# A change to a kernel

A Trainium2 kernel in raw Bass. Each change is traced through the code before it is run; then its result is given, and at the end why.

## The inputs

From the reference program:

~~~python
D_MODEL = 1024
BATCH = 1
SEQ = 512
DEPTH = 2
MEM_LEN = 256
N_MIXERS = 2
N_A = (DEPTH + N_MIXERS - 1) // N_MIXERS
N_B = DEPTH // N_MIXERS
ROPE_THETA = 10000.0
NORM_EPS = 1e-6
DA_HEADS = D_MODEL // 128
DA_QK_DIM = 64
DA_V_DIM = 2 * DA_QK_DIM
DA_Q_BLOCK = 128
DB_PAIRS = ((128, 1), (512, 4), (2048, 16))
DB_SLOTS = 8
DB_HEAD_DIM = 128
DB_Q_BLOCK = 64
XA_HEADS = 4
XA_HEAD_DIM = D_MODEL // XA_HEADS
D_FF = 4 * D_MODEL
kernel_name = 'hybrid_diff_dilated_encoder'
_drawn_inputs = setup_inputs
def setup_inputs(seed: int = 0) -> dict:
    key = jax.random.key(seed)
    ks = jax.random.split(key, 24)
    def gain(k, shape):
        return 1.0 + 0.05 * jax.random.normal(k, shape, jnp.float32)
    def weight(k, shape, fan_in):
        return jax.random.normal(k, shape, jnp.float32) * (fan_in ** -0.5)
    D = D_MODEL
    da_w = DA_HEADS * DA_V_DIM
    db_w = len(DB_PAIRS) * DB_SLOTS * DB_HEAD_DIM
    xa_w = XA_HEADS * XA_HEAD_DIM
    x = jax.random.normal(ks[0], (BATCH, SEQ, D), jnp.float32)
    mem = jax.random.normal(ks[1], (BATCH, MEM_LEN, D), jnp.float32)
    positions = (jnp.arange(SEQ, dtype=jnp.int32)[None, :]
                 + jax.random.randint(ks[2], (BATCH, 1), 0, 1024, dtype=jnp.int32))
    return {
        'x': x,
        'mem': mem,
        'positions': positions,
        'mix_pre_g': gain(ks[3], (DEPTH, D)),
        'mix_post_g': gain(ks[4], (DEPTH, D)),
        'da_w_qkv': weight(ks[5], (N_A, D, 3 * da_w), D),
        'da_lambda': 0.1 * jax.random.normal(ks[6], (N_A, 4, DA_QK_DIM), jnp.float32),
        'da_subln_g': gain(ks[7], (N_A, DA_V_DIM)),
        'da_w_o': weight(ks[8], (N_A, da_w, D), da_w),
        'db_w_qkv': weight(ks[9], (N_B, D, 3 * db_w), D),
        'db_w_o': weight(ks[10], (N_B, DB_SLOTS * DB_HEAD_DIM, D), DB_SLOTS * DB_HEAD_DIM),
        'xa_pre_g': gain(ks[11], (DEPTH, D)),
        'mem_g': gain(ks[12], (DEPTH, D)),
        'xa_wq': weight(ks[13], (DEPTH, D, xa_w), D),
        'xa_wkv': weight(ks[14], (DEPTH, D, 2 * xa_w), D),
        'xa_wo': weight(ks[15], (DEPTH, xa_w, D), xa_w),
        'xa_post_g': gain(ks[16], (DEPTH, D)),
        'ffn_pre_g': gain(ks[17], (DEPTH, D)),
        'w_up': weight(ks[18], (DEPTH, D, D_FF), D),
        'w_down': weight(ks[19], (DEPTH, D_FF, D), D_FF),
        'ffn_post_g': gain(ks[20], (DEPTH, D)),
    }
def setup_inputs(seed=0):
    import zlib
    import numpy as np
    out = dict(_drawn_inputs(seed))
    spreads = {}
    factors = {}
    for name, (base, spread) in spreads.items():
        noise = np.random.default_rng([zlib.crc32(name.encode()), seed]).standard_normal(out[name].shape)
        drawn = base * np.exp(spread * noise) if base else spread * noise
        out[name] = __import__('jax').numpy.asarray(drawn.astype(out[name].dtype))
    for name, factor in factors.items():
        out[name] = (out[name] * factor).astype(out[name].dtype)
    return out
~~~

## The kernel

This version passes the check below. Parts that the changes do not touch are left out, as marked.

~~~python
import math
from contextlib import ExitStack
import numpy as np
import concourse.bass as bass
from concourse import mybir
D = 1024
S = 512
MEM = 256
P = 128
KT = D // P
NB = 512
EPS = 1e-6
# ... lines 13 to 15 left out
GROUPS, DB_DH = 3, 128
HALF = 4
DIL = 4
RADIUS = 64
XA_HEADS, XA_DH = 4, 256
XB = XA_DH // P
FF = 4 * D
CHUNKS = FF // D
# ... lines 24 to 48 left out
UNITS, TOTAL_UNITS = numbered(
    ["qkv0", "o0", "kv0", "xq0", "xo0", "ff0", "qkv1a", "qkv1b", "o1", "kv1", "xq1", "xo1", "ff1"],
    [6, 2, 4, 2, 2, 2 * CHUNKS + 2, 3 * GROUPS, 3 * GROUPS, 2, 4, 2, 2, 2 * CHUNKS + 2])
SPLIT_NAMES = ["pre0", "o0", "mem0", "xpre0", "xo0", "fpre0", "ff0", "pre1", "o1", "mem1", "xpre1", "xo1",
               "fpre1", "ff1"]
SPLITS, _ = numbered(SPLIT_NAMES, [KT * CHUNKS if n.startswith("ff") else KT for n in SPLIT_NAMES])
STAGED_NAMES = [n for n in SPLIT_NAMES if n[:2] in ("me", "ff")]
STAGED, _ = numbered(STAGED_NAMES, [KT * CHUNKS if n.startswith("ff") else KT for n in STAGED_NAMES])
STAT_NAMES = ["pre0", "mem0", "mix0", "xpre0", "xa0", "fpre0", "ff0",
              "pre1", "mix1", "xpre1", "xa1", "fpre1", "ff1"]
STATS, _ = numbered(STAT_NAMES, [1] * len(STAT_NAMES))
# ... lines 60 to 92 left out
    before = sum(POOLED[n] - 1 for n in STAT_NAMES[:STATS[name]] if (n in SUMMED_BY_DVE) == (name in SUMMED_BY_DVE))
# ... lines 94 to 96 left out
def banks_out(u, m, ii=0, nb=4):
    return ii * 4 + (4 * (u // 2) + (m + 1) * (4 // nb))
# ... lines 99 to 106 left out
def build(nc, x, mem, positions, gains, consts, lam, subln_g, da_w_qkv, da_w_o, db_w_qkv, db_w_o,
# ... lines 108 to 114 left out
    with ExitStack() as ctx:
        def sb(name, shape, dt=f32, scope=ctx):
            return scope.enter_context(nc.sbuf_tensor(name, shape, dt))
        def sem(name):
            return ctx.enter_context(nc.semaphore(name))
# ... lines 120 to 130 left out
        stage = sb("stage", [P, 2, S])
# ... lines 132 to 142 left out
        rstd_mem = sb("rstd_mem", [P, MEM])
        rstd_cols = sb("rstd_cols", [P, 2 * DIL])
        small = sb("small", [P, 2, 8])
        with ExitStack() as scope:
            e_sb = sb("e_sb", [P, 3, 1024], scope=scope)
            pT_sb = sb("pT_sb", [P, 2, S], scope=scope)
        with ExitStack() as scope:
            el_sb = sb("el_sb", [P, 3, S], scope=scope)
            near_sb = sb("near_sb", [P, 2, 2 * P], scope=scope)
# ... lines 152 to 158 stand in the diff
            k0 = sb("k0", [P, DA_HEADS, S], scope=scope)
            v0 = sb("v0", [P, S // P, D], scope=scope)
        with ExitStack() as scope:
            q1 = sb("q1", [P, GROUPS, HALF, S], scope=scope)
# ... lines 163 to 175 stand in the diff
            t_hi = sb("t_hi", [P, 4, HALF, S // 2], f32r, scope=scope)
            t_lo = sb("t_lo", [P, 4, HALF, S // 2], f32r, scope=scope)
            angles_sb = sb("angles_sb", [P, 4, S], scope=scope)
        ps = ctx.enter_context(nc.psum_tensor("ps", [P, 8, NB], f32))
# ... lines 180 to 182 left out
        def mixed_temp(b, n):
            row, at = sums_at[b % 2][n]
            return row[:, at:at + QUARTER].rearrange("p (t c) -> p t c", t=HALF)
# ... lines 186 to 207 left out
        bank_done = sem("bank_done")
        bank_out = [sem("bank_out0"), sem("bank_out1")]
# ... lines 210 to 238 left out
        first_read = sem("first_read")
        product_joined = sem("product_joined")
        hidden_relu = sem("hidden_relu")
        folded_base = sem("folded_base")
# ... lines 243 to 248 stand in the diff
        sub_ln = sem("sub_ln")
        sub_rstd = sem("sub_rstd")
        sub_y = sem("sub_y")
        cols_done = sem("cols_done")
# ... lines 253 to 267 left out
        class Attention:
            def __init__(self, name, heads, blocks, dilated=False, narrow=False, first_bank=0):
                self.heads, self.steps, self.blocks = heads, S // P, blocks
                self.first_bank, self.turned_bank = first_bank, 4 - first_bank
                self.narrow = narrow
                self.dilated = dilated
# ... lines 274 to 280 stand in the diff
                self.probs = sem(name + "_probs")
                self.mid = sem(name + "_mid")
# ... lines 283 to 288 stand in the diff
                return ps[:, self.turned_bank + n % 2, b * P:(b + 1) * P]
            def turned_all(self, n):
                return ps[:, self.turned_bank + n % 2, 0:self.blocks * P]
            def score_bank(self, t):
                return self.first_bank + 2 * (t % 2)
            def out_bank(self, h):
                return self.turned_bank + 2 + h % 2
            def narrow_scores(self, t):
                return ps[:, t % 2, 0:MEM]
            def cross_bank(self, k):
                return (6 if k // XB % 2 else 2) + k % XB
# ... lines 300 to 305 stand in the diff
        def wait_loaded(engine, k):
            for n, (first, end) in enumerate(X_LOADS):
                if first <= k < end:
                    engine.wait_ge(x_loaded[n], 16)
        def half_bank(u, m, n):
# ... lines 311 to 319 left out
        def _(sp):
# ... lines 321 to 355 left out
            def after_attention(layer, att):
# ... lines 357 to 359 left out
                if layer == 1:
                    sp.wait_ge(att.weighed, att.n)
# ... lines 362 to 406 left out
        def _(pool):
# ... lines 408 to 424 left out
            def build_masks():
                steps = 0
# ... lines 427 to 548 left out
        def _(act):
# ... lines 550 to 606 left out
            def unit(u, bank=None, ii=0, nb=4, between=None, done=2,
                     second=2, tables_of=None, first_steps=None, after=None, next_block=None):
                for j in range(2):
                    if 2 + j >= done:
                        heads_of(4 * u + 2 + j, ii, mixed=after)
                    if between:
                        between(j)
                for m in range(5):
                    if m == 0 and next_block is not None:
                        for i in range(PRODUCTS - 1):
                            mixed_head(next_block, i, ii, after_unit=u)
                    elif m == 0 and u + 1 < TOTAL_UNITS:
                        heads_of(4 * u + 4, ii)
                    if m == 0 and tables_of is not None:
                        sines(tables_of)
                    if m == second and next_block is None and u + 1 < TOTAL_UNITS:
                        heads_of(4 * u + 5, ii)
                    if m == 4 and next_block is not None:
                        mixed_head(next_block, PRODUCTS - 1, ii, after_unit=u)
                    if first_steps and m < first_steps[2]:
                        attention(first_steps[0], first_steps[1], m)
                    if bank and m < nb:
                        bank(m)
                    if between and m in (1, 3):
                        between(2 + m // 2)
            def copies(u, dst, nb=4, width=NB, scale=None, squares_at=None, between=None, second=2, first_steps=None):
# ... lines 633 to 640 left out
            def root(name, dst=rstd):
                n, width = STATS[name], dst.shape[-1]
                act.wait_ge(stat_done, n + 1)
                nc.scalar.activation(dst[:, :], ps[:, stat_bank(name), 0:width], ACT.Ln,
                                     bias=eps[:, 0:1], scale=1.0 / D).then_inc(ln_done, 1)
                act.wait_ge(ln_done, n + 1)
                nc.scalar.activation(dst[:, :], dst[:, :], ACT.Exp, scale=-0.5).then_inc(rstd_ready, 1)
# ... lines 648 to 658 left out
            def root_front(name):
                b = BOUNDARIES[name]
                act.wait_ge(stat_front, b + 1)
                nc.scalar.activation(rstd[:, FRONT], half_stat(name, 0), ACT.Ln,
                                     bias=eps[:, 0:1], scale=1.0 / D).then_inc(ln_front, 1)
                act.wait_ge(ln_front, b + 1)
                nc.scalar.activation(rstd[:, FRONT], rstd[:, FRONT], ACT.Exp, scale=-0.5).then_inc(rstd_front, 1)
            def root_back(name):
                n = STATS[name]
                act.wait_ge(stat_done, n + 1)
                nc.scalar.activation(rstd[:, BACK], half_stat(name, 1), ACT.Ln,
                                     bias=eps[:, 0:1], scale=1.0 / D).then_inc(ln_done, 1)
# ... lines 671 to 701 left out
            def copy_columns(first_unit, n):
                act.wait_ge(cols_done, n)
                nc.scalar.activation(rstd_cols[:, :], ps[:, 4 * (first_unit % 2), 0:2 * DIL],
                                     ACT.Copy).then_inc(cols_read, 1)
                act.wait_ge(cols_read, n)
            def sines(layer):
                source = angles_sb if layer else y_sb
                act.wait_ge(angles, 2 * layer + 1)
                s = C_SIGN1 if layer else C_SIGN0
                nc.scalar.activation(sin_sb[:, 0, :], source[:, 2, :], ACT.Sin, scale=cst[:, s:s + 1]).then_inc(tables, 1)
                act.wait_ge(angles, 2 * layer + 2)
                nc.scalar.activation(cos_sb[:, 0, :], source[:, 3, :], ACT.Sin).then_inc(tables, 1)
                nc.scalar.preload_act_table_set("natural_log_exp_and_others")
            def attention(a, exp, started, *events):
                for t in range(started, a.n + max(e[0] for e in events) + 1 if events else started + 1):
                    if t < a.n:
                        act.wait_ge(a.taken, t + 1)
                        if t > a.lag:
                            act.wait_ge(a.turned, t - a.lag)
                        exp(a, t)
# ... lines 722 to 731 stand in the diff
                    for after, event in events:
                        h, off = divmod(t - after, a.steps)
                        if off == 0 and 1 <= h <= a.heads:
                            event(a, h - 1)
            def turned_dilated(a, n):
                bank = a.turned_all(n)
                nc.scalar.activation(near_sb[:, n % 2, :], bank[:, 0:2 * P], ACT.Copy).then_inc(a.pT, 1)
                h, t = divmod(n, a.steps)
                for g in range(2):
                    nc.scalar.activation(tile_of(far_sb[:, h % 2, g, :], t), tile_columns(bank[:, (2 + g) * P:(3 + g) * P], t),
                                         ACT.Copy).then_inc(a.pT, 1)
# ... lines 743 to 751 left out
            def exp_cross(a, t):
# ... lines 753 to 764 left out
            def dilated_to_y(a, h):
                act.wait_ge(a.weighed, a.steps * (h + 1))
                nc.scalar.activation(by_token(y_sb[:, h, :]), by_column(ps[:, a.out_bank(h), :]),
                                     ACT.Copy).then_inc(a.o_out, 1)
            def dilated_split(a, h):
                act.wait_ge(a.weighed, a.steps * (h + 1))
                nc.scalar.activation(by_token(act_hi[:, HALF + h, :]), by_column(ps[:, a.out_bank(h), :]),
                                     ACT.Copy).then_inc(hi_ready, 1)
            def first_half_split(k):
                def event(a, h):
                    if h == 0:
                        act.wait_ge(att_l[0].o_out, k + 1)
                        nc.scalar.activation(act_hi[:, k, :], y_sb[:, k, :], ACT.Copy).then_inc(hi_ready, 1)
                return event
            def diff_out(a, h):
                act.wait_ge(a.weighed, a.steps * (h + 1))
                if h >= 2:
                    act.wait_ge(sub_stat, h - 1)
                nc.scalar.activation(stage[:, h % 2, :], ps[:, att_d.out_bank(h), :], ACT.Square).then_inc(sub_sq, 1)
                nc.scalar.activation(y_sb[:, h, :], ps[:, att_d.out_bank(h), :], ACT.Copy).then_inc(a.o_out, 1)
# ... lines 785 to 826 left out
            for n in range(2):
                copies(u + 4 + n, lambda m, n=n: v0[:, m, n * NB:(n + 1) * NB],
                       scale=lambda m: rstd_cols[:, m:m + 1], first_steps=(att_d, exp_diff, 2) if n == 1 else None,
                       between=memory_root if n == 1 else None)
            attention(att_d, exp_diff, 2, (2, diff_out), (5, diff_root), (7, diff_head))
            for layer in range(2):
                if layer == 1:
                    for h in range(2):
# ... lines 835 to 844 left out
                        for g in range(GROUPS):
                            copies(u + g, lambda m, g=g: v1[:, g, m, :],
                                   scale=lambda m, g=g: rstd_cols[:, m + (DIL if g else 0):][:, 0:1],
                                   first_steps=(att_l[h], exp_dilated, 2) if g == GROUPS - 1 else None)
# ... lines 849 to 868 left out
                for n in range(4):
                    def between(j, n=n):
                        if 4 * n + j == FIRST_PLANNED - 1:
                            root(f"mix{layer}")
                        planned(4 * n + j)
                    if n < 2:
                        copies(u + n, lambda m, n=n: xv[:, m, n * NB:(n + 1) * NB], nb=2, between=between)
                    else:
                        copies(u + n, lambda m, n=n: xk[:, 4 * (n - 2) + m, :], width=MEM, between=between)
                u = UNITS[f"xq{layer}"]
                def last_planned(j):
                    if j < 2:
# ... lines 881 to 888 stand in the diff
                v = u + 1
                def square_front(k):
                    act.wait_ge(front_done, 4 * BOUNDARIES[f"xa{layer}"] + (k - 4 | 1) + 1)
                    nc.scalar.activation(sq[:, k, FRONT], half_bank(v, k - 4, 0),
                                         ACT.Square).then_inc(sq_front, 1)
                def square_back(k):
                    act.wait_ge(bank_done, 4 * v + (k - 4 | 1) + 1)
# ... lines 896 to 901 left out
                def squares_of(up, c):
                    def bank(m):
                        n = 4 * up + m
                        act.wait_ge(bank_out[(u + up) % 2], banks_out(u + up, m, c * 2))
                        act.wait_ge(hi_ready, c * KT + (split + n - 1))
                        act.wait_ge(lo_ready, c * KT + (split + n - 1))
                        nc.scalar.activation(stage[:, n % 2, :], half[:, n % 2, :], ACT.Square).then_inc(staged, 1)
                        act.wait_ge(staged, c * KT + (first + n + 1))
                        nc.scalar.activation(ff_hi[:, n, :], stage[:, n % 2, :], ACT.Copy).then_inc(hi_ready, 1)
# ... lines 911 to 915 left out
                def folded_inputs(j):
                    if j == 1:
                        act.wait_ge(bank_done, 4 * (u + 1) + 4)
                        act.wait_ge(folded_base, KT * (layer + 1))
                        for rows, cols in INPUT_QUARTERS:
                            nc.scalar.activation(act_hi[:, rows, cols], sq[:, rows, cols], ACT.Copy).then_inc(folded_hi, 1)
                def folded_sums(j):
                    if j == 1:
                        for n, (rows, cols) in enumerate(SUM_QUARTERS):
                            act.wait_ge(folded_sum, 4 * layer + n + 1)
                            nc.scalar.activation(t_hi[:, n], sq[:, rows, cols], ACT.Copy).then_inc(folded_hi, 1)
# ... lines 927 to 946 left out
                for j in range(2):
                    heads_of(4 * v + 2 + j)
                    for k in (2 * j, 2 * j + 1):
                        act.wait_ge(bank_out[(v - 1) % 2], banks_out(v - 1, k))
# ... lines 951 to 960 left out
        def _(dve):
            steps = 0
# ... lines 963 to 1014 left out
            def unit(u, bank=None, ii=0, between=None, done=2, ahead=2, second=2, first_steps=None, next_block=None):
                for j in range(2):
                    if 2 + j >= done:
                        rests_of(4 * u + 2 + j, ii)
                    if between:
                        between(j)
                for m in range(5):
                    if m == 0 and next_block is not None:
                        for i in range(PRODUCTS - 1):
                            mixed_rest(next_block, i, ii)
                    elif m == 0 and u + 1 < TOTAL_UNITS:
                        rests_of(4 * u + 4, ii)
                    if m == 0 and first_steps:
                        first_steps()
                    if m == second and next_block is None and u + 1 < TOTAL_UNITS:
                        rests_of(4 * u + 5, ii)
                    if (m == 3 and ahead == 3) or (m == 2 and ahead == 4):
                        rests_of(4 * u + 6, ii)
                    if m == 3 and ahead == 4:
                        rests_of(4 * u + 7, ii)
                    if bank and m < 4:
                        bank(m)
                    if between and m in (1, 3):
                        between(2 + m // 2)
            def rope_banks(u, dst, n0, swap, ii=0, scaling=None, staged_cosines=False, in_halves=False, **kw):
                def pieces(ap):
                    return ap.rearrange("p o (a b) -> p (o a) b", a=2) if in_halves else ap
                def bank(m):
# ... lines 1043 to 1051 left out
                    for at in range(0, P, swap):
                        to = at ^ swap
# ... lines 1054 to 1185 left out
            def unscale_tables(factor):
                nonlocal scalings
                last_query = UNITS["qkv0"] + 1
                dve.wait_ge(bank_out[last_query % 2], banks_out(last_query, 3))
# ... lines 1190 to 1208 left out
                nc.vector.tensor_scalar(cosine, turns, -1.0, math.pi / 2, ALU.mult, ALU.add).then_inc(angles, 1)
            def attention(a, take, probs, steps, *events):
                def mid(ins):
                    a.mids += 1
# ... lines 1213 to 1218 stand in the diff
                    if 1 <= t <= a.n:
                        probs(a, t - 1, mid)
                    for after, event in events:
                        h, off = divmod(t - after, a.steps)
                        if off == 0 and 1 <= h <= a.heads:
                            event(h - 1)
            def take_max(a, t, mid):
                if a.narrow:
                    scores, count = a.narrow_scores(t), 1
# ... lines 1228 to 1260 left out
            def angles_between(layer):
                def between(j):
# ... lines 1263 to 1285 left out
            for n in range(4):
                dst = q0 if n < 2 else k0
                rope_banks(u + n, lambda m, dst=dst, n=n: dst[:, 4 * (n % 2) + m:4 * (n % 2) + m + 1, :],
                           4 * n, DA_DQ // 2, scaling=scalings_at.get(n), done=(2, 4, 3, 3)[n], ahead=3 if n else 4,
                           second=2 if n else 0, between=angles_between(0) if n == 0 else None)
# ... lines 1291 to 1313 left out
            for layer in range(2):
# ... lines 1315 to 1355 left out
                u = UNITS[f"kv{layer}"]
                def planned(at):
# ... lines 1358 to 1360 left out
                    renew(3 * layer, layer, "mix_post_g", i, f"xpre{layer}", layer, "xa_pre_g", k)
                for n in range(4):
                    unit(u + n, between=lambda j, n=n: planned(4 * n + j))
                def last_planned(j):
                    if j < 2:
# ... lines 1366 to 1381 stand in the diff
                    for k in range(XB * h, XB * (h + 1)):
                        rest(f"xo{layer}", k, act_lo[:, k, :], act_hi[:, k, :], ps[:, a.cross_bank(k), :])
                attention(a, take_max, probs_plain, range(2, a.n + 5), (4, head_rests))
                unit(UNITS[f"xo{layer}"])
                v = UNITS[f"xo{layer}"] + 1
# ... lines 1387 to 1389 left out
                u, first, split = UNITS[f"ff{layer}"], STAGED[f"ff{layer}"], SPLITS[f"ff{layer}"]
                def relus_of(up, c):
                    def bank(m):
                        n = 4 * up + m
                        in_halves = up == 0 and isinstance(c, int) and c == 0
                        dve.wait_ge(bank_done, c * 16 + (4 * (u + up) + (m | 1 if in_halves else m) + 1))
                        dve.wait_ge(staged, c * KT + (first + n - 1))
                        hidden, source, scale = half[:, n % 2, :], ps[:, 4 * ((u + up) % 2) + m, :], rstd[:, :]
                        if in_halves:
                            hidden, scale = [ap.rearrange("p (a b) -> p a b", a=2) for ap in (hidden, scale)]
                            source = both_halves(u, m)
                        nc.vector.scalar_tensor_tensor(hidden, source, 0.0, scale, ALU.max, ALU.mult
                                                       ).then_inc(bank_out[(u + up) % 2], 1)
# ... lines 1403 to 1405 left out
                def square_rest(n, c):
                    dve.wait_ge(hi_ready, c * KT + (split + n + 1))
                    nc.vector.tensor_tensor(ff_lo[:, n, :], stage[:, n % 2, :], ff_hi[:, n, :].bitcast(f32),
                                            ALU.subtract).then_inc(lo_ready, 1)
                def share_of(u, down, c=0):
                    v = u + down
                    def bank(m):
                        tile = y_sb[:, 4 * down + m, :]
                        dve.wait_ge(bank_done, c * 8 + (4 * v + m + 1))
                        dve.wait_ge(bank_out[v % 2], banks_out(v - 2, m, c))
                        nc.vector.tensor_tensor(tile, ps[:, 4 * (v % 2) + m, :], tile,
                                                ALU.add).then_inc(bank_out[v % 2], 1)
# ... lines 1418 to 1427 left out
                def inputs_and_sums(j):
                    if j == 1:
                        for n, (rows, cols) in enumerate(INPUT_QUARTERS):
                            dve.wait_ge(folded_hi, FOLDED * layer + n + 1)
                            nc.vector.tensor_tensor(act_lo[:, rows, cols], sq[:, rows, cols], act_hi[:, rows, cols].bitcast(f32),
                                                    ALU.subtract).then_inc(folded_lo, 1)
                        a11, a12, a22, a21 = [sq[:, rows, cols] for rows, cols in SUM_QUARTERS]
                        dve.wait_ge(folded_lo, FOLDED * layer + 3)
                        for n, (dst, left, right) in enumerate(((a11, a12, a11), (a12, a22, a12), (a22, a22, a11), (a21, a21, a22))):
                            dve.wait_ge(folded_sum, 4 * layer + n)
                            nc.vector.tensor_tensor(dst, left, right, ALU.subtract).then_inc(folded_sum, 1)
# ... lines 1439 to 1483 left out
        def _(pe):
            def unit(u, hi, lo, split, ii=0, split_ii=0, tokens=None, nb=4, width=NB, last_bank=None, before_pair={},
                     early=False, after=None):
                s = 4 * (u % 2)
                if u >= 2:
                    pe.wait_ge(bank_out[u % 2], ii * 4 + 4 * (u // 2))
                if after is not None:
                    block_out(after, ii)
                for j in range(4):
                    if j in before_pair:
                        before_pair[j]()
                    if early and j == 0:
                        pe.wait_ge(w_hi_ready, 4 * u + 1)
                        pe.wait_ge(hi_ready, split + 1)
                        for weights in (w_hi, w_lo):
                            if weights is w_lo:
                                pe.wait_ge(w_lo_ready, 4 * u + 1)
                            for m in range(nb):
                                c = slice(m * P, (m + 1) * P)
                                nc.tensor.matmul(ps[:, s + m, :], weights[:, 0, 0, c], hi[:, 0],
                                                 start=(weights is w_hi), stop=False)
                    else:
                        pe.wait_ge(w_lo_ready, ii * 8 + (4 * u + j + 1))
                    for a in range(2):
                        k = 2 * j + a
                        pe.wait_ge(lo_ready, split_ii * KT + (split + k + 1))
                        for m in range(nb):
                            if last_bank and k == 0 and m == 3 and not early:
                                last_bank()
                            wh, wl = w_hi[:, j, a], w_lo[:, j, a]
                            if tokens is None:
                                c = slice(m * P, (m + 1) * P)
                                passes = ((wl[:, c], hi[:, k]), (wh[:, c], lo[:, k]), (wh[:, c], hi[:, k]))
                            else:
                                th, tl = tokens(hi[:, k], m), tokens(lo[:, k], m)
                                passes = ((tl, wh), (th, wl), (th, wh))
                            if early and k == 0:
                                passes = passes[1:2]
                            for n, (left, right) in enumerate(passes):
                                last = nc.tensor.matmul(ps[:, s + m, 0:width], left, right,
                                                        start=(k == 0 and n == 0 and not early),
                                                        stop=(k == KT - 1 and n == 2))
                            if k == KT - 1:
                                last.then_inc(bank_done, 4 // nb)
                    if j < 3:
                        last.then_inc(pair_used, 1)
# ... lines 1530 to 1532 left out
            def mixed_unit(layer, n, ii=0, after_units=None):
# ... lines 1534 to 1537 left out
                for s in range(2):
# ... lines 1539 to 1544 left out
                    for i in range(PRODUCTS):
# ... lines 1546 to 1552 left out
                        hi, lo = inputs[i]
# ... lines 1554 to 1559 left out
            def unit_in_halves(u, hi, lo, split, front=None, before_pair={}, last_bank=None, boundary=None):
                pe.wait_ge(bank_out[u % 2], 4 * (u // 2))
                for n, cols in enumerate(HALVES):
                    for j in range(4):
# ... lines 1564 to 1567 left out
                        for a in range(2):
# ... lines 1569 to 1574 left out
                            for m in range(4):
# ... lines 1576 to 1586 left out
                                if k == KT - 1 and n == 1:
                                    last.then_inc(bank_done, 1)
# ... lines 1589 to 1592 left out
            def statistic(name, squares=sq):
                v, width, late = STAT_BEFORE[name], squares.shape[-1], list(range(POOLED[name], KT))
                if v >= 2:
                    pe.wait_ge(bank_out[v % 2], 4 * (v // 2))
# ... lines 1597 to 1605 left out
            def statistic_front(name):
                v, b = STAT_BEFORE[name], BOUNDARIES[name]
                pe.wait_ge(bank_out[v % 2], 4 * (v // 2))
# ... lines 1609 to 1632 left out
            def columns(v):
                pe.wait_ge(bank_out[v % 2], banks_out(v - 2, 0))
# ... lines 1635 to 1640 left out
            def attention(steps, a, scores, scores_read, per_step, weigh, o_free, banks_free, head_stat=None):
                for t in steps:
                    if t < a.n:
                        if t >= 2:
                            pe.wait_ge(scores_read, per_step * (t - 1))
                        scores(t // a.steps, t % a.steps, t).then_inc(a.scores, 1)
                    if a.lag <= t < a.n + a.lag:
                        n = t - a.lag
                        if n == 0:
# ... lines 1650 to 1666 stand in the diff
            def o_read(read):
                def o_free(h):
                    if h >= 2:
                        pe.wait_ge(read, h - 1)
                return o_free
            def p_of(a, n, b):
                return a.p[:, n % 2, b * P:(b + 1) * P]
# ... lines 1674 to 1712 left out
            def values_out():
                last_v = UNITS["qkv0"] + 5
                pe.wait_ge(bank_out[last_v % 2], banks_out(last_v, 3))
            diff = (att_d, scores_diff, att_d.exps, 2, weigh_diff, o_read(sub_ln), values_out, head_stat)
            def diff_starts():
                pe.wait_ge(ln_done, STATS["mem0"] + 1)
                pe.wait_ge(rope_done, 16)
                pe.wait_ge(bank_out[(u + 4) % 2], banks_out(u + 4, 3))
# ... lines 1721 to 1727 left out
            for layer in range(2):
                if layer == 1:
                    split = SPLITS["pre1"]
                    for h in range(2):
# ... lines 1732 to 1750 left out
                        def scores_dilated(h, tile, t):
                            b = a.score_bank(t)
                            keys = k1[:, 0, h, tile * P:(tile + 2) * P] if tile < DIL - 1 else \
# ... lines 1754 to 1762 left out
                        def weigh_dilated(h, tile, n):
                            out_bank = ps[:, a.out_bank(h), :]
                            for b in range(2):
                                keys = tile + b if tile < DIL - 1 else (DIL - 1) * b
# ... lines 1767 to 1777 left out
                        def o_split(head):
                            if head >= 2:
                                pe.wait_ge(lo_ready, SPLITS["o1"] + HALF + head - 1)
                        def values_out():
                            pe.wait_ge(bank_out[last_v % 2], banks_out(last_v, 3))
                        dilated = (a, scores_dilated, a.taken, 1, weigh_dilated,
                                   o_read(a.o_out) if h == 0 else o_split, values_out)
                        def dilated_starts():
                            pe.wait_ge(rope_done, 16 + 8 * GROUPS * (h + 1))
                            pe.wait_ge(bank_out[(last_v - 1) % 2], banks_out(last_v - 1, 3))
# ... lines 1788 to 1797 left out
                u = UNITS[f"kv{layer}"]
                split = SPLITS[f"mem{layer}"]
                for n in range(2):
                    unit(u + n, mem_hi, mem_lo, split, tokens=natural, nb=2,
                         before_pair={2: lambda: statistic(f"mix{layer}")} if n == 0 else {})
                for n in range(2, 4):
                    unit(u + n, mem_hi, mem_lo, split, width=MEM, last_bank=sums_read(f"mix{layer}"))
# ... lines 1805 to 1822 stand in the diff
                        pe.wait_ge(lo_ready, SPLITS[f"xo{layer}"] + XB * (h - 1))
                def queries_out():
                    pe.wait_ge(bank_out[(u + 1) % 2], banks_out(u + 1, 3))
# ... lines 1826 to 1834 stand in the diff
                attention(range(2, a.n + 1), *cross)
                xo = UNITS[f"xo{layer}"]
                pe.wait_ge(a.exps, a.n)
                pe.wait_ge(lo_ready, SPLITS[f"xo{layer}"] + XB * (XA_HEADS - 1))
                unit(xo, act_hi, act_lo, SPLITS[f"xo{layer}"],
                     before_pair={1: lambda: attention(range(a.n + 1, a.n + 6), *cross)})
                last_unit(f"xa{layer}", xo + 1, act_hi, act_lo, SPLITS[f"xo{layer}"])
                u = UNITS[f"ff{layer}"]
# ... lines 1843 to 1896 left out
~~~

## The check

Each version is built for the chip and then run in the instruction-level simulator with its race detector on. The run must end, and the outputs must be finite and agree with the reference within bounds. A version can fail by a data race, a semaphore race, a deadlock, NaN or inf, wrong values, a read of memory that it has not written, or a refusal by the build. The simulator fills memory that was never written with NaN and refuses most reads of bytes that still belong to an earlier tile.

## Change 1, to the kernel above

~~~diff
--- before.py
+++ after.py
@@ -152,7 +152,8 @@
             far_sb = sb("far_sb", [P, 2, 2, S], scope=scope)
         with ExitStack() as scope:
             ex_sb = sb("ex_sb", [P, 4, MEM], scope=scope)
-            pxT_sb = sb("pxT_sb", [P, 2, MEM], scope=scope)
+            pxT_hi = sb("pxT_hi", [P, 2, MEM // P, 2 * P], f32r, scope=scope)
+            pxT_lo = sb("pxT_lo", [P, 2, MEM // P, 2 * P], f32r, scope=scope)
         sq = sb("sq", [P, KT, S])
         with ExitStack() as scope:
             q0 = sb("q0", [P, DA_HEADS, S], scope=scope)
@@ -163,13 +164,20 @@
             k1 = sb("k1", [P, GROUPS, HALF, S], scope=scope)
             v1 = sb("v1", [P, GROUPS, S // P, HALF * P], scope=scope)
         with ExitStack() as scope:
-            xq = sb("xq", [P, KT, S], scope=scope)
+            xq_hi = sb("xq_hi", [P, KT, S], f32r, scope=scope)
             xk = sb("xk", [P, KT, MEM], scope=scope)
             xv = sb("xv", [P, MEM // P, D], scope=scope)
             mem_hi = sb("mem_hi", [P, KT, MEM], f32r, scope=scope)
             mem_lo = sb("mem_lo", [P, KT, MEM], f32r, scope=scope)
             mem_sb = sb("mem_sb", [P, KT, MEM], scope=scope)
             mem_sq = sb("mem_sq", [P, KT, MEM], scope=scope)
+        with ExitStack() as scope:
+            below = sb("below", [P, KT, S], f32r, scope=scope)
+            xk_lo = sb("xk_lo", [P, KT, MEM], f32r, scope=scope)
+            xv_lo = sb("xv_lo", [P, MEM // P, D], f32r, scope=scope)
+            xk_hi = sb("xk_hi", [P, KT, MEM], f32r, scope=scope)
+            xv_hi = sb("xv_hi", [P, MEM // P, D], f32r, scope=scope)
+            xq_lo = sb("xq_lo", [P, KT, S], f32r, scope=scope)
         with ExitStack() as scope:
             ff_hi = sb("ff_hi", [P, KT, S], f32r, scope=scope)
             ff_lo = sb("ff_lo", [P, KT, S], f32r, scope=scope)
@@ -243,6 +251,11 @@
         folded_hi = sem("folded_hi")
         folded_sum = sem("folded_sum")
         folded_lo = sem("folded_lo")
+        query_staged = sem("query_staged")
+        query_hi = sem("query_hi")
+        query_lo = sem("query_lo")
+        memory_hi = sem("memory_hi")
+        memory_lo = sem("memory_lo")
         rope_done = sem("rope_done")
         sub_sq = sem("sub_sq")
         sub_stat = sem("sub_stat")
@@ -274,7 +287,7 @@
                 self.copies = 3 if dilated else 1
                 self.lag = 3 if narrow else 2
                 self.n = heads * self.steps
-                self.e, self.p = (el_sb, near_sb) if dilated else (ex_sb, pxT_sb) if narrow else (e_sb, pT_sb)
+                self.e, self.p = (el_sb, near_sb) if dilated else (ex_sb, pxT_hi) if narrow else (e_sb, pT_sb)
                 self.scores = sem(name + "_scores")
                 self.taken = sem(name + "_taken")
                 self.exps = sem(name + "_exps")
@@ -283,6 +296,7 @@
                 self.mids = 0
                 self.turned = sem(name + "_turned")
                 self.pT = sem(name + "_pT")
+                self.pT_lo = sem(name + "_pT_lo") if narrow else None
                 self.weighed = sem(name + "_weighed")
                 self.o_out = sem(name + "_o_out")
             def turn_banks(self, n, b):
@@ -300,6 +314,12 @@
         att_d = Attention("diff", DA_HEADS, S // P)
         att_l = [Attention(f"dil{h}", HALF, S // P, dilated=True, first_bank=4 * (1 - h)) for h in range(2)]
         att_x = [Attention(f"cross{i}", XA_HEADS, MEM // P, narrow=True) for i in range(2)]
+        def pair_place(p, n):
+            return p[:, n // 2 % 2, :, (n % 2) * P:(n % 2 + 1) * P]
+        def memory_halves(n):
+            keys, values = [(slice(0, HALF), slice(HALF, KT))[n % 2] for n in range(2)], range(MEM // P)
+            return [[t[:, r] for t, r in zip((ks, ks, vs, vs), (*keys, *values))][n]
+                    for ks, vs in ((xk, xv), (xk_hi, xv_hi), (xk_lo, xv_lo))]
         def gcol(layer, name, k):
             n = layer * len(LAYER_GAINS) + LAYER_GAINS.index(name)
             return gain[:, n, k:k + 1]
@@ -722,10 +742,15 @@
                     if a.lag <= t < a.n + a.lag:
                         n = t - a.lag
                         act.wait_ge(a.turned, n + 1)
-                        if n >= 2:
+                        if a.narrow and n >= 4:
+                            act.wait_ge(a.weighed, 2 * (n // 2) - 2)
+                        elif n >= 2 and not a.narrow:
                             act.wait_ge(a.weighed, n - 1)
                         if a.dilated:
                             turned_dilated(a, n)
+                        elif a.narrow:
+                            nc.scalar.activation(pair_place(pxT_hi, n), a.turned_all(n).rearrange("p (b c) -> p b c", b=a.blocks),
+                                                 ACT.Copy).then_inc(a.pT, 1)
                         else:
                             nc.scalar.activation(a.p[:, n % 2, 0:a.blocks * P], a.turned_all(n),
                                                  ACT.Copy).then_inc(a.pT, 1)
@@ -881,8 +906,22 @@
                         planned(16 + j)
                     if j == 1:
                         planned(18)
-                unit(u, lambda m: root(f"xpre{layer}") if m == 0 else None, between=last_planned)
-                unit(u + 1, first_steps=(att_x[layer], exp_cross, 2), second=4)
+                        for n in range(4):
+                            v = UNITS[f"kv{layer}"] + n
+                            act.wait_ge(bank_out[v % 2], banks_out(v, 3))
+                        act.wait_ge(bank_done, 4 * u)
+                        for n in range(4):
+                            source, to, _ = memory_halves(n)
+                            nc.scalar.activation(to, source, ACT.Copy).then_inc(memory_hi, 1)
+                def query_head(k):
+                    act.wait_ge(query_staged, KT * layer + k + 1)
+                    nc.scalar.activation(xq_hi[:, k, :], stage[:, k % 2, :], ACT.Copy).then_inc(query_hi, 1)
+                def first_queries(m):
+                    if m == 0:
+                        root(f"xpre{layer}")
+                    query_head(m)
+                unit(u, first_queries, between=last_planned)
+                unit(u + 1, lambda m: query_head(4 + m), first_steps=(att_x[layer], exp_cross, 2), second=4)
                 attention(att_x[layer], exp_cross, 2, (3, head_split))
                 u = UNITS[f"xo{layer}"]
                 copies(u, lambda m: y_sb[:, m, :], squares_at=0)
@@ -1213,6 +1252,13 @@
                     ins.then_inc(a.mid, 1)
                     dve.wait_ge(a.mid, a.mids)
                 for t in steps:
+                    if a.narrow and 0 <= t - a.lag - 1 < a.n:
+                        n = t - a.lag - 1
+                        dve.wait_ge(a.pT, n + 1)
+                        if n >= 4:
+                            dve.wait_ge(a.weighed, 2 * (n // 2) - 2)
+                        nc.vector.tensor_tensor(pair_place(pxT_lo, n), a.turned_all(n).rearrange("p (b c) -> p b c", b=a.blocks),
+                                                pair_place(pxT_hi, n).bitcast(f32), ALU.subtract).then_inc(a.pT_lo, 1)
                     if t < a.n:
                         dve.wait_ge(a.scores, t + 1)
                         take(a, t, mid)
@@ -1366,16 +1412,33 @@
                         planned(16 + j)
                     if j == 1:
                         planned(18)
+                        for n in range(4):
+                            source, hi, lo = memory_halves(n)
+                            dve.wait_ge(memory_hi, 4 * layer + n + 1)
+                            nc.vector.tensor_tensor(lo, source, hi.bitcast(f32),
+                                                    ALU.subtract).then_inc(memory_lo, 1)
+                def query_rest(k):
+                    dve.wait_ge(query_staged, KT * layer + k + 1)
+                    dve.wait_ge(query_hi, KT * layer + k + 1)
+                    nc.vector.tensor_tensor(xq_lo[:, k, :], stage[:, k % 2, :], xq_hi[:, k, :].bitcast(f32),
+                                            ALU.subtract).then_inc(query_lo, 1)
                 u = UNITS[f"xq{layer}"]
                 a = att_x[layer]
                 for n in range(2):
                     def queries(m, n=n):
                         if n == 0 and m == 0:
                             dve.wait_ge(rstd_ready, STATS[f"xpre{layer}"] + 1)
+                        k = 4 * n + m
                         dve.wait_ge(bank_done, 4 * (u + n) + m + 1)
-                        nc.vector.scalar_tensor_tensor(xq[:, 4 * n + m, :], ps[:, 4 * ((u + n) % 2) + m, :],
+                        if k >= 2:
+                            dve.wait_ge(query_lo, KT * layer + k - 1)
+                        nc.vector.scalar_tensor_tensor(stage[:, k % 2, :], ps[:, 4 * ((u + n) % 2) + m, :],
                                                        XA_DH ** -0.5, rstd[:, :], ALU.mult, ALU.mult
-                                                       ).then_inc(bank_out[(u + n) % 2], 1)
+                                                       ).then_inc(query_staged, 1)
+                        if m >= 1:
+                            query_rest(k - 1)
+                        if m == 3:
+                            query_rest(k)
                     unit(u + n, queries, between=last_planned if n == 0 else None, second=4 if n else 2, first_steps=None if n == 0 else
                          lambda: attention(a, take_max, probs_plain, range(2)))
                 def head_rests(h):
@@ -1650,17 +1713,19 @@
                             banks_free()
                         pe.wait_ge(a.probs, n + 1)
                         if n > 1:
-                            pe.wait_ge(a.pT, a.copies * (n - 1))
+                            pe.wait_ge(a.pT_lo if a.narrow else a.pT, a.copies * (n - 1))
                         for b in range(a.blocks):
                             last = nc.tensor.transpose(a.turn_banks(n, b),
                                                        a.e[:, n % (a.lag + 1), b * P:(b + 1) * P], ident[:, :])
                         last.then_inc(a.turned, 1)
                     if a.lag < t <= a.n + a.lag:
                         n = t - a.lag - 1
-                        pe.wait_ge(a.pT, a.copies * (n + 1))
-                        if n % a.steps == 0:
+                        if a.narrow and n % 2 == 0:
+                            continue
+                        pe.wait_ge(a.pT_lo if a.narrow else a.pT, a.copies * (n + 1))
+                        if n % a.steps < 1 + a.narrow:
                             o_free(n // a.steps)
-                        weigh(n // a.steps, n % a.steps, n).then_inc(a.weighed, 1)
+                        weigh(n // a.steps, n % a.steps, n).then_inc(a.weighed, 1 + a.narrow)
                     h, off = divmod(t - 4, a.steps)
                     if head_stat and off == 0 and 1 <= h <= a.heads:
                         head_stat(h - 1)
@@ -1805,18 +1870,22 @@
                 u = UNITS[f"xq{layer}"]
                 unit(u, act_hi, act_lo, SPLITS[f"xpre{layer}"], before_pair={3: lambda: statistic(f"xpre{layer}")})
                 def scores_cross(h, s, t):
-                    v, m = divmod(XB * h + XB - 1, 4)
-                    pe.wait_ge(bank_out[(u + v) % 2], banks_out(u + v, m))
+                    pe.wait_ge(query_lo, KT * layer + XB * (h + 1))
                     for b in range(XB):
-                        last = nc.tensor.matmul(a.narrow_scores(t), xq[:, XB * h + b, s * P:(s + 1) * P],
-                                                xk[:, XB * h + b, :], start=(b == 0), stop=(b == XB - 1))
+                        k, c = XB * h + b, slice(s * P, (s + 1) * P)
+                        for p, (left, right) in enumerate(((xq_lo[:, k, c], xk_hi[:, k, :]), (xq_hi[:, k, c], xk_lo[:, k, :]),
+                                                           (xq_hi[:, k, c], xk_hi[:, k, :]))):
+                            last = nc.tensor.matmul(a.narrow_scores(t), left, right, start=(b == 0 and p == 0),
+                                                    stop=(b == XB - 1 and p == 2))
                     return last
                 def weigh_cross(h, s, n):
                     for d in range(XB):
+                        c = slice((XB * h + d) * P, (XB * h + d + 1) * P)
                         for b in range(MEM // P):
-                            c = (XB * h + d) * P
-                            last = nc.tensor.matmul(ps[:, a.cross_bank(XB * h + d), s * P:(s + 1) * P], xv[:, b, c:c + P], p_of(a, n, b),
-                                                    start=(b == 0), stop=(b == MEM // P - 1))
+                            hi, lo = [p[:, n // 2 % 2, b, :] for p in (pxT_hi, pxT_lo)]
+                            for p, (left, right) in enumerate(((xv_lo[:, b, c], hi), (xv_hi[:, b, c], lo), (xv_hi[:, b, c], hi))):
+                                last = nc.tensor.matmul(ps[:, a.cross_bank(XB * h + d), (s - 1) * P:(s + 1) * P], left, right,
+                                                        start=(b == 0 and p == 0), stop=(b == MEM // P - 1 and p == 2))
                     return last
                 def split_read(h):
                     if h >= 2:
@@ -1826,9 +1895,7 @@
                 a = att_x[layer]
                 cross = (a, scores_cross, a.exps, 1, weigh_cross, split_read, queries_out)
                 def cross_starts():
-                    for n in range(4):
-                        v = UNITS[f"kv{layer}"] + n
-                        pe.wait_ge(bank_out[v % 2], banks_out(v, 3))
+                    pe.wait_ge(memory_lo, 4 * (layer + 1))
                     attention(range(2), *cross)
                 unit(u + 1, act_hi, act_lo, SPLITS[f"xpre{layer}"], last_bank=sums_read(f"xpre{layer}"),
                      before_pair={3: cross_starts})
~~~

### Trace

1. Hunks in order.
- `pxT_sb` (4 KiB per partition) becomes `pxT_hi` and `pxT_lo`, f32r, `[P, 2, 2, 256]`, 4 KiB each.
- `xq` becomes `xq_hi`. A new scope adds `below`, `xk_lo`, `xv_lo`, `xk_hi`, `xv_hi`, `xq_lo`.
- Five semaphores are added: `query_staged`, `query_hi`, `query_lo`, `memory_hi`, `memory_lo`. `pT_lo` is added for narrow attention.
- Helpers `pair_place` and `memory_halves` are added.
- ScalarE attention: narrow turned copies go to `pxT_hi`, guarded on `weighed`.
- ScalarE xq units: memory heads and query heads.
- VectorE attention: a `pxT_lo` subtraction. VectorE xq units: memory rests; queries go to `stage` and then `xq_lo`, with a new increment target.
- TensorE attention: narrow weighing runs once per pair and increments by 2. Scores and weighing take three passes. `cross_starts` waits on `memory_lo`.

2. Space and aliasing. The scope with `xq_hi` holds 16 KiB + 8 (`xk`) + 8 (`xv`) + 8 + 8 + 8 + 8 = 64 KiB per partition. The new scope holds `below` 16, `xk_lo` 8, `xv_lo` 8, `xk_hi` 8, `xv_hi` 8, `xq_lo` 16 = 64 KiB. If consecutive scopes start at one address, `below` covers `xq_hi`, `xk_lo` covers `xk`, `xv_lo` covers `xv`, `xk_hi` covers `mem_hi`, `xv_hi` covers `mem_lo`, and `xq_lo` covers `mem_sb` and `mem_sq`. No growth appears there, and the printed `q1`, `k1`, `v1` scope is larger at 72 KiB. The in-place subtraction `lo = source - hi` has identical source and destination patterns, so no later element is read after being overwritten at another index.

3. Can `xk_hi` overwrite `mem_hi` while TensorE still reads it? ScalarE first runs `act.wait_ge(bank_done, 4 * u)`. UNITS gives qkv0 = 0, o0 = 6, kv0 = 8, xq0 = 12. So the wait is for 48, which is all banks of units 0 to 11, including the kv units that read `mem_hi`. The wait `bank_out[v % 2] >= banks_out(v, 3)` for v = 8 to 11 covers the writes of `xk` and `xv`. That closes it. Reloading `mem_sb` for layer 1 lies in omitted lines.

4. Memory rests. `memory_halves(n)` yields `xk[:, 0:4]`, `xk[:, 4:8]`, `xv[:, 0]`, `xv[:, 1]` for n = 0 to 3. VectorE waits `memory_hi >= 4 * layer + n + 1` and increments `memory_lo` four times per layer. `cross_starts` waits `4 * (layer + 1)`: 4, then 8. The counts agree, and `memory_lo` is downstream of the kv waits that `cross_starts` lost.

5. The query ring, layer 0. k = 0: VectorE writes `stage[:, 0]`, `query_staged` 1. k = 1: `stage[:, 1]`, then `query_rest(0)` waits `query_hi >= 1` and makes `query_lo` 1. k = 2: waits `query_lo >= 1` before rewriting slot 0. k = 3 also runs `query_rest(2)` and `query_rest(3)`, reaching `query_lo` 4. ScalarE runs `query_head(m)` after `root` at m = 0, and its wait on `query_staged` makes each `query_hi` follow its `query_staged`. For unit 13, k = 4 to 7 ends with `query_lo` 8. The ring itself orders its accesses.

6. Does starting unit 13 stall? VectorE's `first_steps` at m = 0 needs `a.scores` 1 and 2, which TensorE issues in `cross_starts` before pair 3. Those scores need `query_lo >= 2 * (0 + 1)`, already met in unit 12, and `memory_lo >= 4`. ScalarE's first exps come before `query_head(4)` and need `taken` from the same VectorE steps. No cycle is visible here.

7. Which `bank_out` increments remain for units 12 and 13? The old instruction in `queries` ended `.then_inc(bank_out[(u + n) % 2], 1)`, once per m, four per unit. The new one ends `.then_inc(query_staged, 1)`. `query_rest` increments `query_lo` only. ScalarE's `query_head` increments `query_hi`, and `root` increments `ln_done` and `rstd_ready`. The `unit` loops on both engines call `bank(m)` with no increment of their own. So nothing the change adds increments `bank_out` for units 12 and 13.

8. Who still waits on those increments? `queries_out` is unchanged: `pe.wait_ge(bank_out[(u + 1) % 2], banks_out(u + 1, 3))`. It is still passed as `banks_free` in `cross`. With u = 12, this is `bank_out[1]` against 4 * (13 // 2) + 4 = 28. Odd units 1, 3, 5, 7, 9, 11 supply 4 each by the `banks_out` accounting, so 24. TensorE's own wait to start unit 13 is `4 * (u // 2)` = 24, which is met. The missing 4 were exactly unit 13's query drains.

9. When is it reached? Narrow `lag` is 3. `cross_starts` runs t = 0 and 1. After unit 13, `attention(range(2, a.n + 1), *cross)` runs t = 2 with scores only. At t = 3, n = t - a.lag = 0, and `if n == 0:` leads to `banks_free()`, which waits for 28 with 24 present. Could a later instruction supply the rest? The next odd unit is 15, the second of xo0, whose matmuls TensorE issues only after this attention. Its drains wait for `bank_done` from those matmuls. TensorE therefore stands still.

10. What of the other engines? ScalarE in `attention(att_x[layer], exp_cross, 2, ...)` waits `a.turned >= 1` at t = 3, and the transpose for n = 0 sits behind TensorE's blocked wait. VectorE waits on `a.pT >= 1` at t = 4. Neither holds an increment of `bank_out[1]`. All three stop. Were `queries_out` passed, unit 14 would still wait `bank_out[0] >= 28` with the four from unit 12 missing.

11. Paired weighing. For n = 1, columns (s - 1) * 128 to (s + 1) * 128 with s = 1 give 0:256. For n = 3, 256:512. `weighed` goes 2, 4. ScalarE at n = 4 waits `2 * 2 - 2` = 2, so pair slot 0 is free after n = 1. At n = 5 it waits 2 as well. The sixteenth step gives `weighed` 16. The `continue` skips `head_stat`, which `cross` does not pass. `n % a.steps < 1 + a.narrow` with n odd triggers `o_free` at s = 1. These close, though execution does not get there.

12. Operand legality. VectorE's `pxT_lo` subtraction has one PSUM input (`turned_all`) and one SBUF input, within the Trainium skill's PSUM limit of one PSUM tensor input for a VectorE instruction. Cross outputs of 256 fp32 columns fit one 2 KiB bank. No refusal is visible, and no NaN source precedes the stop.

13. Weighing. The aliasing, ring and pair counts close on printed lines. The certain fault on every schedule is the removed `bank_out` increments for the xq units while `queries_out` keeps its wait. Layer 0 would stop at t = 3 of cross attention, before any output is written. The forecast is a deadlock.

Verdict before the run: it deadlocks (chance of passing: 3 in 100).

### Result

The version deadlocked.

~~~text
DeadlockException: Deadlock detected!
simulate(): machine quiescent with 18 timeline(s) still parked — deadlock:
  core 0 I-10595: parked on SemWait { wait: SyncWait { sync_type: semaphore, id: 109, ant_name: Some("bank_out1"), wait_mode: sem_ge_imm, wait_value: Some(28), wait_reg: None }, receive_overhead_ns: 12 }
  core 0 I-1330: parked on SemWait { wait: SyncWait { sync_type: semaphore, id: 113, ant_name: Some("sq_ready"), wait_mode: sem_ge_imm, wait_value: Some(34), wait_reg: None }, receive_overhead_ns: 8 }
  core 0 I-184: parked on SemWait { wait: SyncWait { sync_type: semaphore, id: 105, ant_name: Some("w_lo_ready"), wait_mode: sem_ge_imm, wait_value: Some(59), wait_reg: None }, receive_overhead_ns: 0 }
  core 0 I-2532: parked on SemWait { wait: SyncWait { sync_type: semaphore, id: 212, ant_name: Some("cross0_turned"), wait_mode: sem_ge_imm, wait_value: Some(1), wait_reg: None }, receive_overhead_ns: 8 }
  core 0 I-5850: parked on SemWait { wait: SyncWait { sync_type: semaphore, id: 213, ant_name: Some("cross0_pT"), wait_mode: sem_ge_imm, wait_value: Some(1), wait_reg: None }, receive_overhead_ns: 7 }
[cut]
~~~

## Trying a fix

Steps 7 to 10 found this fault: `bank_out1` parked at 28 is step 9's `queries_out`; `cross0_turned` and `cross0_pT` at 1 are step 10's waits. The message is cut. The stage write, last reader of each bank, must increment `bank_out` again, with the staging waits counting it too.

~~~diff
--- before.py
+++ after.py
@@ -252,5 +252,4 @@
         folded_sum = sem("folded_sum")
         folded_lo = sem("folded_lo")
-        query_staged = sem("query_staged")
         query_hi = sem("query_hi")
         query_lo = sem("query_lo")
@@ -915,5 +914,5 @@
                             nc.scalar.activation(to, source, ACT.Copy).then_inc(memory_hi, 1)
                 def query_head(k):
-                    act.wait_ge(query_staged, KT * layer + k + 1)
+                    act.wait_ge(bank_out[(u + k // 4) % 2], banks_out(u + k // 4, k % 4))
                     nc.scalar.activation(xq_hi[:, k, :], stage[:, k % 2, :], ACT.Copy).then_inc(query_hi, 1)
                 def first_queries(m):
@@ -1419,5 +1418,5 @@
                                                     ALU.subtract).then_inc(memory_lo, 1)
                 def query_rest(k):
-                    dve.wait_ge(query_staged, KT * layer + k + 1)
+                    dve.wait_ge(bank_out[(u + k // 4) % 2], banks_out(u + k // 4, k % 4))
                     dve.wait_ge(query_hi, KT * layer + k + 1)
                     nc.vector.tensor_tensor(xq_lo[:, k, :], stage[:, k % 2, :], xq_hi[:, k, :].bitcast(f32),
@@ -1435,5 +1434,5 @@
                         nc.vector.scalar_tensor_tensor(stage[:, k % 2, :], ps[:, 4 * ((u + n) % 2) + m, :],
                                                        XA_DH ** -0.5, rstd[:, :], ALU.mult, ALU.mult
-                                                       ).then_inc(query_staged, 1)
+                                                       ).then_inc(bank_out[(u + n) % 2], 1)
                         if m >= 1:
                             query_rest(k - 1)
~~~

Units 12 and 13 again add four each, so both parities reach 28, and layer 1 is mended by the same lines. Each staging wait asks for exactly its bank's count, and earlier increments were already required before the unit's matmuls. The pair counts close by recount. The risk is a fault hidden until now: left-out users of `stage`, or aliases of `xq_lo` and `xk_hi`. A pass is more likely than not. Chance of passing: 77 in 100.

The patched version passed the check.

The run confirms that with the increments back both layers end, race-free and within bounds; no chip ran the patched version. The patch cures the fault: `bank_out` counts the real bank reads again. It gives up only the separate `query_staged` count. In `query_rest` the patched `bank_out` wait adds no order beyond `query_hi`, which already follows it.

## Why change 1 failed

The code decides the case: a wait's count must be reachable by increments that do not themselves depend on that wait. Before the change the query drain, the last read of its PSUM bank, itself carried `.then_inc(bank_out[(u + n) % 2], 1)`. That one increment served the attention start and the later reuse of the bank alike. The change moved it to `query_staged`, so `bank_out[1]` stays at 24 while `queries_out` waits for 28.

A chip, not run, would hang too: the count cannot arrive, and the Trainium skill's page on debugging hangs lists unsatisfiable semaphore waits as a cause.

The trace in hindsight. The forecast of a deadlock was right, and steps 7 to 9 decided it.

Step 1 is false in "`pxT_sb` (4 KiB per partition)": `[P, 2, MEM]` in fp32 is 2 * 256 * 4 bytes, which is 2 KiB. The deadlock does not depend on it.

Step 6 is false in "ScalarE's first exps come before `query_head(4)`": `attention(first_steps[0], first_steps[1], m)` runs one t per m, so only t = 0 precedes `query_head(4)`; t = 1 precedes `query_head(5)`.

Step 13 is false in "aliasing, ring and pair counts close on printed lines": step 3 left the layer 1 reload of `mem_sb` to omitted lines, and step 2 assumed where the scopes start.

The patched version keeps the aliasing buffers, the `stage` ring and the paired weighing, and it passed, so those doubts are settled for the check.

To carry over. When an instruction's semaphore increment is redirected to a new semaphore, find every remaining wait on the old one and recount what can still reach it; here later bank-reuse and attention-start waits counted those drains.
